# A change to a kernel

A Trainium2 kernel in raw Bass. Each change is traced through the code before it is run; then its result is given, and at the end why.

## The inputs

From the reference program:

~~~python
D_MODEL = 1024
BATCH = 1
SEQ = 512
DEPTH = 1
DEC_BATCH = 8
DEC_SEQ = 8
PAST_LEN = 1024
PAGE_SIZE = 128
GLA_HEADS = 4
GLA_DK = 64
GLA_DV = 128
GLA_GATE_RANK = 16
GLA_TAU = 16.0
GLA_CHUNK = 64
NSA_HEADS = 8
NSA_KV_HEADS = 2
NSA_GROUP = NSA_HEADS // NSA_KV_HEADS
NSA_HD = 64
CMP_LEN = 32
CMP_STRIDE = 16
SEL_BLOCK = 64
N_SEL = 8
WINDOW = 512
NSA_QBLOCK = 128
N_EXPERTS = 32
TOP_K = 4
D_EXPERT = 1024
SWIGLU_LIMIT = 7.0
SWIGLU_ALPHA = 1.702
MOE_BLOCK = 128
RMS_EPS = 1e-6
NEG_INF = -1e30
FORCE_SCORE = 1e4
GLA_QK_WIDTH = GLA_HEADS * GLA_DK
GLA_WIDTH = GLA_HEADS * GLA_DV
NSA_WIDTH = NSA_HEADS * NSA_HD
NSA_KV_WIDTH = 2 * NSA_KV_HEADS * NSA_HD
IN_SPLITS = (GLA_QK_WIDTH, GLA_QK_WIDTH, GLA_WIDTH, GLA_WIDTH, GLA_GATE_RANK,
             NSA_WIDTH, NSA_KV_WIDTH, NSA_KV_WIDTH, NSA_KV_WIDTH, 3 * NSA_HEADS)
D_IN = sum(IN_SPLITS)
MIX_WIDTH = GLA_WIDTH + NSA_WIDTH
kernel_name = "hymba_gla_nsa_moe_adaln_step"
~~~

The reference program's inputs, by name, type and shape:

~~~text
x_prompt: float32 [1, 512, 1024]
x_sample: float32 [8, 8, 1024]
c_prompt: float32 [1, 1024]
c_sample: float32 [8, 1024]
cache_cmp: float32 [1, 80, 128, 2, 2, 64]
cache_sel: float32 [1, 80, 128, 2, 2, 64]
state_win: float32 [1, 8, 512, 2, 2, 64]
state_gla: float32 [1, 8, 4, 64, 128]
page_table: int32 [8, 8]
w_ada: float32 [1, 1024, 6144]
b_ada: float32 [1, 6144]
g_mix: float32 [1, 1024]
g_ffn: float32 [1, 1024]
w_in: float32 [1, 1024, 2856]
w_a2: float32 [1, 16, 256]
b_a: float32 [1, 256]
g_gla: float32 [1, 128]
phi_pe: float32 [1, 2, 32, 64]
phi_w: float32 [1, 2, 2048, 64]
w_out: float32 [1, 1024, 1024]
w_router: float32 [1, 1024, 32]
b_router: float32 [1, 32]
w_gate: float32 [1, 32, 1024, 1024]
b_gate: float32 [1, 32, 1024]
w_up: float32 [1, 32, 1024, 1024]
b_up: float32 [1, 32, 1024]
w_down: float32 [1, 32, 1024, 1024]
b_down: float32 [1, 32, 1024]
g_final: float32 [1024]
~~~

## The kernel

This version passes the check below. Parts that the changes do not touch are left out, as marked.

~~~python
from contextlib import ExitStack
import numpy as np
import concourse.bass as bass
from concourse import mybir
F32 = mybir.dt.float32
F32R = mybir.dt.float32r
BF16 = mybir.dt.bfloat16
I32 = mybir.dt.int32
U32 = mybir.dt.uint32
ALU = mybir.AluOpType
ACT = mybir.ActivationFunctionType
AX = mybir.AxisListType
P = 128
D = 1024
KT = D // P
SEQ = 512
NSEQ, TS = 8, 8
NTOK = SEQ + NSEQ * TS
TILES = [(t * P, P) for t in range(SEQ // P)] + [(SEQ, NSEQ * TS)]
NT = len(TILES)
ST = NT - 1
PAST, PAGE = 1024, 128
GH, DK, DV, GRANK, CHUNK = 4, 64, 128, 16, 64
KVH, GRP, HD = 2, 4, 64
# ... lines 25 to 32 left out
C_NQ = C_GA + GRANK
C_KC, C_KS, C_KW = C_NQ + 512, C_NQ + 768, C_NQ + 1024
# ... lines 35 to 38 left out
GAPS = 16
NCMP_P = SEQ // GAPS - 1
NCMP_S = PAST // GAPS - 1
# ... lines 42 to 44 left out
    cols, parts, at = {}, [], 0
# ... lines 46 to 81 left out
CONST_COLS, CONST_ARRAY, N_CONST_A, N_CONST_B = constants()
class Core:
    def __init__(self, nc, ctx, io):
        self.nc, self.ctx, self.io = nc, ctx, io
# ... lines 86 to 88 left out
        self.top = 0
        self.sems, self.carried = [], []
    def sem(self, name, carry=False):
        s = self.nc.alloc_semaphore(name=name)
        (self.carried if carry else self.sems).append(s)
        return s
# ... lines 95 to 100 left out
    def take(self, words):
        at = self.top
        self.top += (words + 7) // 8 * 8
        return self.arena[:, at:at + words]
    def const(self, name):
        at, n = CONST_COLS[name]
        return self.consts[:, at:at + n]
class Stack:
    def __init__(self, core, at, end, tensor=None):
        self.tensor, self.at, self.end = core.arena if tensor is None else tensor, at, end
    def take(self, words):
        at = self.at
        self.at += (words + 7) // 8 * 8
        assert self.at <= self.end, (self.at, self.end)
        return self.tensor[:, at:at + words]
# ... lines 116 to 123 left out
    shape = list(ap.shape)
    return ap.unsqueeze(dim).to_broadcast(shape[:dim] + [n] + shape[dim:])
def project(core):
    nc, io, ps = core.nc, core.io, core.psum
    mod, proj, x, consts = core.mod, core.proj, core.x, core.consts
    ident = core.const("ident")
    own = Stack(core, core.z0, ARENA)
# ... lines 131 to 153 left out
    s_const, s_c, s_x, s_b, s_g = (core.sem(n) for n in ("const_in", "c_in", "x_in", "b_ada_in", "g_mix_in"))
# ... lines 155 to 163 left out
    core.s_const = s_const
    core.mod_d = nc.dram_tensor("modulation", [9, 6 * D], F32).ap()
    s_modout = core.sem("mod_out")
    with nc.Block() as block:
# ... lines 168 to 235 left out
        def _(dve):
# ... lines 237 to 247 left out
            for who in range(2):
                rows = P if who == 0 else TILES[ST][1]
                bank = 4 if who == 0 else 0
                for n in range(4):
                    dve.wait_ge(s_exps, 4 * who + n + 1)
                    dst = ada[0:rows, 2 * who + n // 2, (n % 2) * 512:(n % 2) * 512 + 512]
# ... lines 254 to 349 left out
def gla(core):
    nc, io, ps = core.nc, core.io, core.psum
    proj, feat, mix = core.proj, core.feat, core.mix
    ident = core.const("ident")
    own = Stack(core, core.z0, core.z1)
# ... lines 355 to 370 left out
    maskp = core.const("gla_p").bitcast(I32)
    masks = core.const("gla_s").bitcast(I32)
    s_in, s_out = core.sem("gla_in"), core.sem("gla_out")
    s_zero, s_ft, s_fa, s_fd = (core.sem(n) for n in ("gla_zeroed", "feat_ps", "feat_by_act", "feat_by_dve"))
    s_z, s_zc, s_l, s_cum, s_e, s_df, s_ke = (core.sem(n) for n in ("gate_ps", "gate_copied", "softplus", "cum_ready", "decays", "to_end", "end_decay"))
    s_qk, s_kend, s_ktp, s_kt = (core.sem(n) for n in ("qk_decayed", "kend_ready", "kt_ps", "kt_ready"))
    s_atp, s_att, s_u, s_s, s_o = (core.sem(n) for n in ("att_ps", "att_ready", "upd_ps", "state_ready", "o_ps"))
    s_kb, s_ub, s_sb = (core.sem(n) for n in ("kb_ready", "updb_ps", "stateb_ready"))
    s_osb, s_ssq, s_r4, s_er, s_mix = (core.sem(n) for n in ("o_copied", "o_sumsq", "o_rstd", "r_exp", "gla_mixed"))
# ... lines 380 to 385 stand in the diff
        return feat[64 * h:64 * h + 64, QN + e:QN + GRP:2, t0:t0 + n], q[:, 2 * h:2 * h + 2, 0:n]
    with nc.Block() as block:
        @block.sync
        def _(sp):
            sp.dma_start(scan, io["consts"][:, N_CONST_A + N_CONST_B:]).then_inc(s_in, 16)
            sp.dma_start(wa2[0:GRANK, :], io["w_a2"].rearrange("a r n -> (a r) n")).then_inc(s_in, 16)
            with nc.allow_non_contiguous_dma(reason="256 biases, one per partition"):
                sp.dma_start(ba, io["b_a"].rearrange("a (j p) -> p (a j)", j=2)).then_inc(s_in, 16)
# ... lines 394 to 399 stand in the diff
            for o, c in ((6, C_KC), (7, C_KS)):
                sp.dma_start(io[f"out_{o}"].rearrange("a b t c h d -> (a b t) (c h d)"),
                             proj[0:64, ST, c:c + 256]).then_inc(core.s_kvout, 16)
            for b in range(NSEQ):
                sp.dma_start(io["out_8"][0, b, SEQ - TS:SEQ].rearrange("t c h d -> t (c h d)"),
                             proj[TS * b:TS * b + TS, ST, C_KW:C_KW + 256]).then_inc(core.s_kvout, 16)
# ... lines 406 to 411 stand in the diff
            sp.dma_start(io["out_9"].rearrange("a b (j e) d v -> (a e d) (b j) v", e=2),
                         ss.rearrange("p b j v -> p (b j) v")).then_inc(s_out, 16)
            sp.wait_ge(s_out, 32)
            sp.wait_ge(core.s_kvout, core.n_kvout)
        @block.gpsimd
        def _(pool):
# ... lines 418 to 423 stand in the diff
                pj = proj[0:n, t, :]
                srcs = [pj[:, c:c + P] for c in (C_NQ, C_NQ + P, C_NQ + 2 * P, C_NQ + 3 * P,
# ... lines 426 to 430 left out
                for i, src in enumerate(srcs):
                    last = pe.transpose(ps[:, base + i // 4, (i % 4) * P:(i % 4) * P + n], src, ident[0:n, 0:n])
                    if i in (3, 7):
                        last.then_inc(s_ft, 1)
                pe.transpose(ps[0:GRANK, base + 2, 2 * P:2 * P + n], pj[:, C_GA:C_GA + GRANK],
                             ident[0:n, 0:n]).then_inc(s_ft, 1)
            pe.wait_ge(s_fa, 4 * NT)
            pe.wait_ge(s_fd, 3 * NT)
            pe.wait_ge(s_in, 80)
# ... lines 440 to 494 left out
        def _(act):
# ... lines 496 to 518 left out
            for t, (t0, n) in enumerate(TILES):
# ... lines 520 to 525 left out
                link(act.activation(r4[0:n, 1, t, :], r4[0:n, 0, t, :], ACT.Ln, scale=1.0 / DV,
                                    bias=core.const("eps")[0:n, :]))
                act.activation(r4[0:n, 1, t, :], r4[0:n, 1, t, :], ACT.Exp, scale=-0.5).then_inc(s_r4, 1)
        @block.vector
        def _(dve):
# ... lines 531 to 605 left out
            for b in range(NSEQ):
                if b >= 2:
                    dve.wait_ge(s_ub, b - 1)
                dve.tensor_scalar(kb[0:64, b % 2, :], kt[0:64, ST, :], core.const("seq_of")[0:64, b:b + 1], None,
                                  ALU.mult).then_inc(s_kb, 1)
                if b == 0:
                    finish_tile(ST - 1)
                if b >= 1:
                    dve.wait_ge(s_ub, b)
                    state_step(ss[:, b - 1], ss[:, b - 1], (b - 1) % 2, 8 + b - 1).then_inc(s_sb, 1)
# ... lines 616 to 621 stand in the diff
    own = Stack(core, core.z0, core.z1)
    NB = NCMP_S
    core.kc = own.take((NSEQ + 1) * NB).rearrange("p (s n) -> p s n", n=NB)
# ... lines 625 to 773 stand in the diff
    core.table = top.take(64).bitcast(I32)
    core.sel = top.take(4 * PAST // PAGE * 256).rearrange("p (u k n) -> p u k n", u=4, k=PAST // PAGE)
    core.win = core.proj[:, 0:ST, 0:SEQ // P * 256].rearrange("p u (k n) -> p u k n", k=SEQ // P)
    core.s_table = core.sem("table2_in", carry=True)
    core.s_sel = [core.sem(f"sel_in{i}", carry=True) for i in range(4)]
    core.s_win = [core.sem(f"old_win_in{i}", carry=True) for i in range(4)]
def load_past(core, eng, b):
    cache = core.io["cache_sel"].rearrange("a n t c h d -> (a n) t (c h d)")
    old_win = core.io["state_win"].rearrange("a b (k p) c h d -> (a b) p k (c h d)", p=P)
    for k in range(PAST // PAGE):
        at = b * PAST // PAGE + k
        page = eng.value_load(core.table[0:1, at:at + 1], min_val=0, max_val=cache.shape[0] - 1)
        eng.dma_start(core.sel[:, b % 4, k, :], cache[bass.ds(page, 1), :, :].rearrange("n t c -> (n t) c")
                      ).then_inc(core.s_sel[b % 4], 16)
    eng.dma_start(core.win[:, b % 4, :, :], old_win[b]).then_inc(core.s_win[b % 4], 16)
def prompt_attention(core):
    nc, io, ps = core.nc, core.io, core.psum
    proj, feat, mix, ident, kc, vc = core.proj, core.feat, core.mix, core.const("ident"), core.kc, core.vc
    own = Stack(core, core.z_att, core.z1)
    core.gates = own.take(NT * 24).rearrange("p (t n) -> p t n", t=NT)
    core.identb = own.take(P // 2).bitcast(BF16)
    core.maskb = own.take((P + 256 + 8 + 8 * NCMP_P) // 2).bitcast(BF16)
    core.z_samp = own.at
# ... lines 797 to 808 left out
    s_zero, s_prep, s_ge = core.sem("kz_zeroed"), core.sem("prompt_prep"), core.sem("gates_exp")
    s_scw, s_scs, s_scc = core.sem("win_scores"), core.sem("sel_scores"), core.sem("cmp_scores")
    s_mx, s_p = core.sem("max_ready"), core.sem("probs_ready")
    s_pt, s_pta, s_ptd, s_o, s_ou = (core.sem(n) for n in ("pT_ps", "pT_by_act", "pT_by_dve", "po_ps", "po_used"))
# ... lines 813 to 815 left out
    with nc.Block() as block:
        @block.gpsimd
        def _(pool):
            for h in range(KVH):
                rows = slice(64 * (1 - h), 64 * (1 - h) + 64)
                pool.memset(kz[rows, :, h, :], 0.0).then_inc(s_zero, 1)
                pool.memset(kzc[rows, h * NCMP_P:(h + 1) * NCMP_P], 0.0).then_inc(s_zero, 1)
            pool.wait_ge(core.s_table, 16)
            load_past(core, pool, 1)
            load_past(core, pool, 3)
        @block.sync
        def _(sp):
            sp.dma_start(core.table[0:1, 0:NSEQ * PAST // PAGE],
                         core.io["page_table"].rearrange("b n -> (b n)").unsqueeze(0)).then_inc(core.s_table, 16)
            sp.wait_ge(core.s_table, 16)
            load_past(core, sp, 0)
            load_past(core, sp, 2)
        def move_pT(eng, k, copy):
            u, r = divmod(k, NR)
            nb = u // GRP + 1
# ... lines 836 to 841 left out
        def _(act):
            act.activation(gates[:, 0:ST, :], proj[:, 0:ST, C_NG:C_NG + 24], ACT.Exp, scale=-1.0)
            act.activation(gates[0:64, ST, :], proj[0:64, ST, C_NG:C_NG + 24], ACT.Exp, scale=-1.0).then_inc(s_ge, 1)
            def exps(u):
                nk = (u // GRP + 1) * P
                act.wait_ge(s_mx, u + 1)
                for h in range(KVH):
                    act.activation(pc[:, u % 2, h, :], ps[:, 4, h * NCMP_P:(h + 1) * NCMP_P], ACT.Exp, scale=SC,
                                   bias=mx[:, u % 2, h:h + 1], accum_out=su[:, u % 2, h:h + 1])
                for b in range(2):
                    for h in range(KVH):
                        last = act.activation(pp[:, u % 2, b, h, 0:nk], ps[:, 2 * b + h, 0:nk], ACT.Exp, scale=SC,
                                              bias=mx[:, u % 2, 2 + 2 * b + h:3 + 2 * b + h],
# ... lines 855 to 864 left out
        def _(dve):
            link = linker(dve, s_dve)
            dve.wait_ge(s_zero, 4)
            for h in range(KVH):
                rows = slice(64 * h, 64 * h + 64)
# ... lines 870 to 873 left out
            at = 0
# ... lines 875 to 978 left out
def sample_attention(core):
    nc, io, ps = core.nc, core.io, core.psum
    proj, feat, mix, ident, kc, vc = core.proj, core.feat, core.mix, core.const("ident"), core.kc, core.vc
    gates, identb, maskb = core.gates, core.identb, core.maskb
    own = Stack(core, core.z_samp, core.z1 - 4 * PAST // PAGE * 256 - 64)
# ... lines 984 to 1005 left out
    number = {x: n for n, x in enumerate(rounds)}
    s_zero, s_q, s_gd, s_gr = (core.sem(n) for n in ("qs_zeroed", "qs_ready", "gates_out", "gate_rows_in"))
    s_tr, s_ea, s_ed = core.sem("tr_ps"), core.sem("tr_by_act"), core.sem("tr_by_dve")
# ... lines 1009 to 1014 left out
    def evacuate(eng, n, copy):
        kind, i, r = rounds[n]
        src = ps[:, T0 + n % 3, :]
        eng.wait_ge(s_tr, n + 1)
        if kind == "p":
            rows = 64 if r == 2 else P
            nb = 3 if r == 2 else 4
            return copy(pT[0:rows, 4 * r:4 * r + nb, :], src[0:rows, 0:nb * P].rearrange("p (k n) -> p k n", n=P))
        s, q = divmod(r, 3)
        if q < 2:
            return copy(kTs[:, s, q * 512:(q + 1) * 512], src)
        return copy(kTw[:, s, :], src)
    def by_act(n):
        return n % 2 == 0
    with nc.Block() as block:
        @block.sync
        def _(sp):
            sp.dma_start(gate_d, gates[0:R, ST, :]).then_inc(s_gd, 16)
            sp.wait_ge(s_gd, 16)
            for b in range(NSEQ):
                sp.dma_start(grow[64 * (b % 2):64 * (b % 2) + 64, b // 2, :],
                             gate_d[TS * b:TS * b + TS, :].rearrange("t (q b) -> q t b", b=3)).then_inc(s_gr, 16)
            for b in range(4, NSEQ, 2):
                sp.wait_ge(s_pv, (b - 4) // 2 + 1)
                load_past(core, sp, b)
            for u in range(2):
                sp.wait_ge(s_rout[u], 64 * NU // 2)
            sp.dma_start(mix[0:R, ST, 512:1024].rearrange("p (q d) -> p q d", d=HD),
                         nsa_d.rearrange("h g b t d -> (b t) (h g) d")).then_inc(s_back, 16)
            sp.wait_ge(s_back, 16)
        @block.gpsimd
        def _(pool):
            pool.memset(qs, 0.0).then_inc(s_zero, 1)
            pool.memset(pc, 0.0).then_inc(s_zero, 1)
            for i in range(NU):
                pool.wait_ge(s_res, i + 1)
                for s in range(2):
                    for h in range(KVH):
                        pool.dma_start(nsa_d[h, :, 2 * i + s, :, :],
                                       res[64 * s + 32 * h:64 * s + 32 * h + 32, i % 2, h * HD:(h + 1) * HD]
                                       ).then_inc(s_rout[i % 2], 16)
                if 2 * i + 5 < NSEQ:
                    pool.wait_ge(s_pv, i + 1)
                    load_past(core, pool, 2 * i + 5)
        @block.scalar
        def _(act):
            def copy(o, s):
                return act.activation(o, s, ACT.Copy)
            def turn(ns):
                for n in ns:
                    if by_act(n):
                        evacuate(act, n, copy).then_inc(s_ea, 1)
# ... lines 1067 to 1085 left out
            def turn(ns):
                for n in ns:
                    if not by_act(n):
                        evacuate(dve, n, dve.tensor_copy).then_inc(s_ed, 1)
# ... lines 1090 to 1147 left out
        def _(pe):
# ... lines 1149 to 1152 left out
            def evacuated(n):
                pe.wait_ge(s_ea, sum(by_act(x) for x in range(n + 1)))
                pe.wait_ge(s_ed, sum(not by_act(x) for x in range(n + 1)))
            def keys(i):
                for r in range(6):
# ... lines 1158 to 1165 left out
                    for k in range(4):
                        src = sel[:, b % 4, 4 * q + k, 0:P] if q < 2 else win[:, b % 4, k, 0:P]
                        last = pe.transpose(ps[:, T0 + n % 3, k * P:(k + 1) * P], src, ident)
                    last.then_inc(s_tr, 1)
            def scores(i):
# ... lines 1171 to 1176 left out
                def rows(s, bank, a, b, rhs, stop):
# ... lines 1178 to 1191 left out
            def weights(i):
# ... lines 1193 to 1210 left out
                for s in range(2):
                    b, c = 2 * i + s, slice(64 * s, 64 * s + 64)
                    def group(br, terms):
                        for k, (w, v) in enumerate(terms):
                            last = pe.matmul(ps[c, O, br * P:(br + 1) * P], w, v, start=(k == 0), stop=(k == len(terms) - 1))
                        return last
# ... lines 1217 to 1234 left out
def output_and_router(core):
    nc, io, ps = core.nc, core.io, core.psum
    x, mix, ident = core.x, core.mix, core.const("ident")
    own = Stack(core, core.pf, core.z1)
    core.gate2 = own.take(2 * D).rearrange("p (w n) -> p w n", w=2)
    core.blocks = own.take(NSLOT + 5).bitcast(I32)
    core.z_moe = own.at
# ... lines 1242 to 1269 left out
    filler = own.take(BLK * 2).bitcast(I32).rearrange("p (c w) -> p c w", w=2)
    zero = upper.take(D)
    bparts = upper.take(3 * 3 * D // 2).bitcast(BF16).rearrange("p (a n) -> p a n", a=3)
    core.h2_d = nc.dram_tensor("h2_rows", [NTOK + BLK, D], F32).ap()
    core.ffn_d = nc.dram_tensor("ffn_rows", [NTOK + BLK, D], F32).ap()
    core.slot_d = nc.dram_tensor("slot_rows", [NSLOT * BLK, 2], I32).ap()
    core.bias_d = nc.dram_tensor("bias_parts", [NE, 3, 3 * D], BF16).ap()
    (s_w, s_wo, s_b, s_rt, s_exp, s_exps, s_exd, s_mt, s_mta, s_mtd, s_yp, s_res, s_rs, s_h, s_hd, s_hd1, s_htp, s_ht, s_lp,
     s_lg, s_nv, s_ew, s_ohr, s_rk, s_cnt, s_slot, s_blk, s_fill, s_bp, s_bo, s_wb, s_tok, s_zero, s_zo) = (core.sem(n) for n in (
         "g_ffn_in", "w_out_in", "biases_in", "router_in", "prompt_mod_in", "sample_mod_in", "scales_ready", "mixT_ps",
         "mixT_by_act", "mixT_by_dve", "y_ps", "residual", "rstd2_ready", "h2_ready", "h2_out0", "h2_out1", "h2T_ps",
# ... lines 1281 to 1293 stand in the diff
                         ).then_inc(s_exp, 16)
            sp.dma_start(gate2[:, 0, :], core.mod_d[0:1, 5 * D:6 * D].to_broadcast([P, D])).then_inc(s_exp, 16)
            sp.dma_start(gffn, io["g_ffn"].to_broadcast([P, D])).then_inc(s_w, 16)
            for s in range(NSEQ):
                rows = slice(TS * s, TS * s + TS)
                sp.dma_start(ex[rows, 1, :, :].rearrange("p v n -> p (v n)"),
                             core.mod_d[1 + s:2 + s, 2 * D:5 * D].to_broadcast([TS, 3 * D])).then_inc(s_exps, 16)
                sp.dma_start(gate2[rows, 1, :], core.mod_d[1 + s:2 + s, 5 * D:6 * D].to_broadcast([TS, D])
                             ).then_inc(s_exps, 16)
            for i, name in enumerate(("b_gate", "b_up", "b_down")):
                sp.dma_start(b32[0:NE, i * D:(i + 1) * D], io[name][0]).then_inc(s_b, 16)
            sp.wait_ge(s_zero, 1)
# ... lines 1306 to 1322 left out
        def _(pool):
            link = linker(pool, s_pool)
            pool.memset(zero, 0.0).then_inc(s_zero, 1)
# ... lines 1326 to 1341 left out
            for t, (t0, n) in enumerate(TILES):
                for j in range(TOPK):
                    pool.indirect_dma_start(core.slot_d, bass.IndirectOffsetOnAxis(ap=slot[0:n, t, j:j + 1].bitcast(U32), axis=0),
                                            pair[0:n, t, j, :].bitcast(I32), None).then_inc(s_scat, 16)
            pool.wait_ge(s_scat, 16 * NT * TOPK)
# ... lines 1347 to 1401 left out
        def _(act):
            link = linker(act, s_act)
            for t, (t0, n) in enumerate(TILES):
                act.wait_ge(s_mt, t + 1)
                act.activation(mixT[:, 0:4, t0:t0 + n], ps[:, 2 * (t % 2), 0:4 * n].rearrange("p (k n) -> p k n", k=4),
                               ACT.Copy).then_inc(s_mta, 1)
            for t, (t0, n) in enumerate(TILES):
                act.wait_ge(s_res, t + 1)
                link(act.activation(junk[0:n, :], x[0:n, t, :], ACT.Square, accum_out=stat[0:n, t:t + 1]))
                link(act.activation(stat[0:n, NT + t:NT + t + 1], stat[0:n, t:t + 1], ACT.Ln,
                                    scale=1.0 / D, bias=core.const("eps")[0:n, :]))
                act.activation(stat[0:n, NT + t:NT + t + 1], stat[0:n, NT + t:NT + t + 1], ACT.Exp,
                               scale=-0.5).then_inc(s_rs, 1)
                act.wait_ge(s_htp, t + 1)
                act.activation(h2T[:, :, 0:n].rearrange("p (a k) n -> p a k n", a=2),
                               ps[:, 0:2, 0:4 * n].rearrange("p a (k n) -> p a k n", k=4), ACT.Copy).then_inc(s_ht, 1)
                act.wait_ge(s_nv, t + 1)
                act.activation(wt[0:n, t, :], v8[0:n, t, 0:TOPK], ACT.Exp, bias=nv0[0:n, t:t + 1],
                               accum_out=wsum[0:n, t:t + 1]).then_inc(s_ew, 1)
        @block.vector
        def _(dve):
            link = linker(dve, s_dve)
            link(dve.memset(ones, 1.0))
            dve.tensor_copy(beforeb, core.const("before"))
            dve.tensor_copy(onesb, bcast(core.const("one")[:, 0], 1, P))
            dve.tensor_copy(pair.bitcast(I32)[:, :, :, 0], bcast(core.const("token"), 2, TOPK)).then_inc(s_wb, 1)
            def scales(who, rows):
                dve.wait_ge(s_exps if who else s_exp, 32 * NSEQ if who else 32)
                dve.scalar_tensor_tensor(ex[0:rows, who, 2, :], ex[0:rows, who, 2, :], 1.0, gffn[0:rows, :], ALU.add, ALU.mult
                                         ).then_inc(s_exd, 1)
            for t, (t0, n) in enumerate(TILES):
                dve.wait_ge(s_mt, t + 1)
# ... lines 1434 to 1439 stand in the diff
                dve.wait_ge(s_lp, t + 1)
                dve.tensor_tensor(lg[0:n, t, :], ps[0:n, 2 + t % 2, 0:NE], br[0:n, :], ALU.add).then_inc(s_lg, 1)
# ... lines 1442 to 1450 left out
                with nc.allow_low_precision(reason="sums of 0 and 1 that are 0 or 1"):
# ... lines 1452 to 1456 left out
            for t, (t0, n) in enumerate(TILES):
# ... lines 1458 to 1468 left out
                dve.tensor_tensor(x[0:n, t, :], x[0:n, t, :], hh, ALU.add).then_inc(s_res, 1)
# ... lines 1470 to 1474 left out
                dve.tensor_tensor(hh, hh, ex[0:n, who, 1, :], ALU.add).then_inc(s_h, 1)
# ... lines 1476 to 1491 left out
            dve.tensor_copy(core.blocks[one, :], ek[one, :]).then_inc(s_blk, 1)
# ... lines 1493 to 1506 left out
    core.moe = Stack(core, 0, words, core.named("expert_buffers", core.z_moe, words))
# ... lines 1508 to 1516 left out
def experts(core):
    nc, ps = core.nc, core.psum
    blocks = core.blocks
# ... lines 1520 to 1524 left out
    own = core.moe
    ident, one = own.take(P), own.take(1)
    w, s_w = core.w, core.s_w
    bias = own.take(3 * D // 2).bitcast(BF16).rearrange("p (m n) -> p m n", m=3)
# ... lines 1529 to 1547 left out
    def landed(j, prev):
        half = j // 2 + (0 if prev is None else 4)
        number = j if prev is None else first_of(prev) + j
        return w[:, half % LANDING, QK * (j % 2):QK * (j % 2 + 1)], half, number
    def used_blocks(eng, n=4):
        return [eng.value_load(blocks[0:1, NSLOT + i:NSLOT + i + 1], min_val=NTOK * TOPK // BLK - i, max_val=NSLOT - i)
                for i in range(n)]
    with nc.Block() as block:
        @block.sync
        def _(sp):
# ... lines 1558 to 1577 left out
            for dst, name in ((ident, "ident"), (one, "one")):
                at, n = CONST_COLS[name]
# ... lines 1580 to 1673 left out
            def turn(src, sem):
                v = src.rearrange("s (p k) -> s k p", k=KT)
                for kt in range(KT):
                    last = pe.transpose(ps[:, TB + kt // 4, (kt % 4) * P:(kt % 4 + 1) * P], v[:, kt, :], ident)
                last.then_inc(sem, 1)
# ... lines 1679 to 1781 left out
        def _(dve):
            nb, nb1, nb2, _ = used_blocks(dve)
            dve.memset(ones, 1.0).then_inc(s_ones, 1)
            def rest_part(j, prev):
                v, _, number = landed(j, prev)
# ... lines 1787 to 1818 left out
            def step(k, prev, last=False):
                at = first_of(prev)
# ... lines 1821 to 1838 left out
def combine(core):
    nc, io = core.nc, core.io
    x, gate2 = core.x, core.gate2
    own = Stack(core, core.z_moe, ARENA)
# ... lines 1843 to 1846 left out
    s_gf, s_one, s_x, s_rs, s_o, s_out, s_act, s_dve = (core.sem(n) for n in (
        "g_final_in", "stat_filled", "x_final", "rstd3_ready", "out_ready", "out_stored", "act_p8", "dve_p8"))
    s_f = [core.sem(f"sums_in{t}") for t in range(NT)]
    with nc.Block() as block:
        @block.sync
        def _(sp):
            for t, (t0, n) in enumerate(TILES):
                sp.dma_start(f[0:n, t, :], core.ffn_d[t0:t0 + n, :]).then_inc(s_f[t], 16)
                if t == 0:
                    sp.dma_start(gfin, io["g_final"].unsqueeze(0).to_broadcast([P, D])).then_inc(s_gf, 16)
            for t, (t0, n) in enumerate(TILES):
                sp.wait_ge(s_o, t + 1)
                dst = io["out_0"][0, t0:t0 + n, :] if t < ST else io["out_1"].rearrange("b t d -> (b t) d")
                sp.dma_start(dst, out[0:n, t, :]).then_inc(s_out, 16)
            sp.wait_ge(s_out, 16 * NT)
        @block.scalar
        def _(act):
            link = linker(act, s_act)
            for t, (t0, n) in enumerate(TILES):
                act.wait_ge(s_x, t + 1)
                if t == 0:
                    act.wait_ge(s_one, 1)
                last = act.activation(junk[0:n, t % 2, :], x[0:n, t, :], ACT.Square, accum_out=stat[0:n, t:t + 1])
                if t < NT - 1:
                    link(last)
            link(last)
            link(act.activation(stat[:, NT:2 * NT], stat[:, 0:NT], ACT.Ln, scale=1.0 / D, bias=core.const("eps")))
            act.activation(stat[:, NT:2 * NT], stat[:, NT:2 * NT], ACT.Exp, scale=-0.5).then_inc(s_rs, 1)
        @block.vector
        def _(dve):
            link = linker(dve, s_dve)
            dve.memset(stat, 1.0).then_inc(s_one, 1)
            def finish(t):
                n = TILES[t][1]
                dve.scalar_tensor_tensor(out[0:n, t, :], x[0:n, t, :], stat[0:n, NT + t:NT + t + 1], gfin[0:n, :],
                                         ALU.mult, ALU.mult).then_inc(s_o, 1)
            for t, (t0, n) in enumerate(TILES):
                dve.wait_ge(s_f[t], 16)
                link(dve.tensor_tensor(f[0:n, t, :], f[0:n, t, :], gate2[0:n, int(t == ST), :], ALU.mult))
                dve.tensor_tensor(x[0:n, t, :], x[0:n, t, :], f[0:n, t, :], ALU.add).then_inc(s_x, 1)
            dve.wait_ge(s_gf, 16)
            dve.wait_ge(s_rs, 1)
            for t in range(NT):
                finish(t)
STAGES = [project, gla, compress, prompt_attention, sample_attention, output_and_router, experts, combine]
INPUTS = ["x_prompt", "x_sample", "c_prompt", "c_sample", "cache_cmp", "cache_sel", "state_win", "state_gla",
          "page_table", "w_ada", "b_ada", "g_mix", "g_ffn", "w_in", "w_a2", "b_a", "g_gla", "phi_pe", "phi_w", "w_out",
          "w_router", "b_router", "w_gate", "b_gate", "w_up", "b_up", "w_down", "b_down", "g_final"]
KV = (2, KVH, HD)
OUTPUTS = [(1, SEQ, D), (NSEQ, TS, D), (1, 1, SEQ) + KV, (1, 1, SEQ) + KV, (1, 1, SEQ) + KV, (1, 1, GH, DK, DV),
           (1, NSEQ, TS) + KV, (1, NSEQ, TS) + KV, (1, NSEQ, SEQ) + KV, (1, NSEQ, GH, DK, DV)]
ZONE = ARENA - 22464 - NT * D - NF * NTOK
def build(nc, io, stages=None):
    with ExitStack() as ctx:
# ... lines 1901 to 1906 stand in the diff
        core.proj = core.proj_flat.rearrange("p (t n) -> p t n", t=NT)
        core.z0, core.z1 = core.top, core.top + ZONE
        mixed = Stack(core, core.z1, ARENA)
        core.mix = mixed.take(NT * D).rearrange("p (t d) -> p t d", t=NT)
        core.feat = mixed.take(NF * NTOK).rearrange("p (i n) -> p i n", i=NF)
# ... lines 1912 to 1914 left out
def kernel(**inputs):
# ... lines 1916 to 1918 left out
    arrays, io = {}, {}
    for name in INPUTS:
        a = np.ascontiguousarray(inputs[name])
        arrays["in_" + name] = a
        io[name] = nc.dram_tensor("in_" + name, a.shape, mybir.dt.from_np(a.dtype), kind="ExternalInput").ap()
    arrays["consts"] = CONST_ARRAY
    io["consts"] = nc.dram_tensor("consts", CONST_ARRAY.shape, F32, kind="ExternalInput").ap()
    for i, shape in enumerate(OUTPUTS):
        io[f"out_{i}"] = nc.dram_tensor(f"out_{i}", shape, F32, kind="ExternalOutput").ap()
# ... lines 1928 to 1930 left out
~~~

## The check

Each version is built for the chip and then run in the instruction-level simulator with its race detector on. The run must end, and the outputs must be finite and agree with the reference within bounds. A version can fail by a data race, a semaphore race, a deadlock, NaN or inf, wrong values, a read of memory that it has not written, or a refusal by the build. The simulator fills memory that was never written with NaN and refuses most reads of bytes that still belong to an earlier tile.

## Change 1, to the kernel above

~~~diff
--- before.py
+++ after.py
@@ -380,6 +380,7 @@
     s_dve, s_act = core.sem("dve_p2"), core.sem("act_p2")
     core.s_kvout = core.sem("kv_stored")
     core.n_kvout = 0
+    page_buffers(core)
     BPB = 3
     def queries(bank, t0, n, h, e):
         q = ps[64 * e:64 * e + 64, bank, :].rearrange("p (i n) -> p i n", i=4)
@@ -394,6 +395,16 @@
             sp.dma_start(ggla, io["g_gla"].to_broadcast([P, DV])).then_inc(s_in, 16)
             sp.dma_start(ss, io["state_gla"].rearrange("a b (j e) d v -> (a e d) (b j) v", e=2)
                          .rearrange("p (b j) v -> p b j v", j=2)).then_inc(s_in, 16)
+            sp.dma_start(core.page_no[0:1, 0:2 * NTILE], io["page_table"].rearrange("b n -> (b n)").unsqueeze(0)
+                         ).then_inc(core.s_pageno, 16)
+            for h in range(KVH):
+                rows = slice(64 * h, 64 * h + 64)
+                for c in range(2):
+                    for u in range(2):
+                        sp.dma_start(core.phi[rows, c, :, 64 * u:64 * u + 64],
+                                     io["phi_w"][0, c, u * GAPS * HD:(u + 1) * GAPS * HD].rearrange("(l d) n -> d l n", d=HD)
+                                     ).then_inc(core.s_phi, 16)
+                sp.dma_start(core.pe_in[0:2 * CL, rows], io["phi_pe"].rearrange("a c l d -> (a c l) d")).then_inc(core.s_phi, 16)
             for o, c in ((2, C_KC), (3, C_KS), (4, C_KW)):
                 sp.dma_start(io[f"out_{o}"].rearrange("a b (t p) c h d -> p (a b t) (c h d)", p=P),
                              proj[:, 0:ST, c:c + 256]).then_inc(core.s_kvout, 16)
@@ -406,6 +417,9 @@
             sp.dma_start(io["out_8"][0, :, 0:SEQ - TS].rearrange("b t c h d -> b (t c h d)"),
                          io["state_win"][0, :, TS:SEQ].rearrange("b t c h d -> b (t c h d)")).then_inc(core.s_kvout, 16)
             core.n_kvout = 16 * (6 + NSEQ)
+            sp.wait_ge(core.s_pageno, 16)
+            for i, page in page_numbers(core, sp, 0, range(SLOTS // 2)):
+                load_page(core, sp, 0, i, page)
             sp.wait_ge(s_s, 1 + SEQ // CHUNK)
             sp.dma_start(io["out_5"].rearrange("a b (j e) d v -> (a b e d) j v", e=2), st[:, 0, :, :]).then_inc(s_out, 16)
             sp.wait_ge(s_sb, NSEQ)
@@ -418,6 +432,9 @@
             pool.memset(qd, 0.0).then_inc(s_zero, 1)
             pool.memset(att, 0.0).then_inc(s_zero, 1)
             pool.memset(qdb, 0.0).then_inc(s_zero, 1)
+            pool.wait_ge(core.s_pageno, 16)
+            for i, page in page_numbers(core, pool, 1, range(SLOTS // 2)):
+                load_page(core, pool, 1, i, page)
         @block.tensor
         def _(pe):
             for t, (t0, n) in enumerate(TILES):
@@ -616,6 +633,26 @@
             dve.wait_ge(s_ub, NSEQ)
             state_step(ss[:, NSEQ - 1], ss[:, NSEQ - 1], (NSEQ - 1) % 2, 8 + NSEQ - 1).then_inc(s_sb, 1)
             finish_tile(ST)
+CL = 2 * GAPS
+SLOTS = 8
+NTILE = NSEQ * PAST // (2 * PAGE)
+SUBS = PAST // GAPS
+def page_buffers(core):
+    own = Stack(core, 0, core.z_consts)
+    core.phi = own.take(2 * GAPS * P).rearrange("p (c l n) -> p c l n", c=2, l=GAPS)
+    early = own.take(SLOTS // 2 * 512).rearrange("p (u n) -> p u n", u=SLOTS // 2)
+    core.pages = [early[:, i, :] for i in range(SLOTS // 2)]
+    core.pe_in = own.take(P)
+    core.page_no = own.take(64).bitcast(I32)
+    core.s_phi, core.s_pageno = (core.sem(n, carry=True) for n in ("phi_in", "page_numbers_in"))
+    core.s_page = [core.sem(f"page_in{i}", carry=True) for i in range(SLOTS)]
+def page_numbers(core, eng, u, tiles):
+    return [(i, eng.value_load(core.page_no[0:1, 2 * i + u:2 * i + u + 1], min_val=0, max_val=core.io["cache_cmp"].shape[1] - 1))
+            for i in tiles]
+def load_page(core, eng, u, i, page):
+    cache = core.io["cache_cmp"].rearrange("a n t c h d -> (a n) t (c h d)")
+    eng.dma_start(core.pages[i % SLOTS][:, 256 * u:256 * u + 256],
+                  cache[bass.ds(page, 1), :, :].rearrange("n t c -> (n t) c")).then_inc(core.s_page[i % SLOTS], 16)
 def compress(core):
     nc, io, ps = core.nc, core.io, core.psum
     proj, ident = core.proj, core.const("ident")
@@ -625,149 +662,158 @@
     core.vc = own.take((NSEQ + 1) * P).rearrange("p (s n) -> p s n", n=P)
     kc, vc = core.kc, core.vc
     core.z_att = own.at
-    CL = 2 * GAPS
-    phi = own.take(2 * CL * P).rearrange("p (c l n) -> p c l n", c=2, l=CL)
-    RING = 2 * PAST // PAGE
-    rows = own.take(RING * 256).rearrange("p (u n) -> p u n", u=RING)
-    kvT = own.take(2 * 2 * PAST).rearrange("p (c s n) -> p c s n", c=2, s=2)
-    pe_in, peb = own.take(P), own.take(2)
-    vT = own.take(2 * NB).rearrange("p (s n) -> p s n", n=NB)
-    table = own.take(64).bitcast(I32)
-    NPG = NSEQ * PAST // PAGE
-    NGRP = 1 + NSEQ // 2
-    NP0 = SEQ // PAGE // 2
-    PAIRS = [(0, 0, q) for q in range(NP0)] + [(g, s, q) for g in range(1, NGRP) for s in range(2)
-                                               for q in range(PAST // PAGE // 2)]
-    PPG = RING // 2
-    UPTO = [NP0 + PPG * g for g in range(NGRP)]
-    def group(g):
-        return (NSEQ, 1, NCMP_P) if g == 0 else (2 * g - 2, 2, NCMP_S)
-    def starts(i):
-        g = PAIRS[i][0]
-        return g if g > 0 and i == UPTO[g - 1] + 1 else None
-    s_in, s_zero, s_pt = (core.sem(n) for n in ("phi_in", "phi_zeroed", "table_in"))
-    s_page = [core.sem(f"page_in{i}") for i in range(RING)]
-    s_tr, s_tra, s_trd, s_acc = (core.sem(n) for n in ("kvT_ps", "kvT_by_act", "kvT_by_dve", "cmp_ps"))
-    s_peT, s_pec, s_pebc = (core.sem(n) for n in ("peT_ps", "peT_ready", "pe_bias"))
-    s_kc, s_vt, s_vtp, s_vc = (core.sem(n) for n in ("kc_ready", "vT_ready", "vc_ps", "vc_ready"))
-    cache = io["cache_cmp"].rearrange("a n t c h d -> (a n) t (c h d)")
+    phi, pe_in = core.phi, core.pe_in
+    late = own.take(SLOTS // 2 * 512).rearrange("p (u n) -> p u n", u=SLOTS // 2)
+    core.pages = pages = core.pages + [late[:, i, :] for i in range(SLOTS // 2)]
+    HALF = NSEQ // 2
+    AT_P, AT_PE = HALF * PAST, HALF * PAST + SEQ
+    COLS = AT_PE + CL
+    SUB_P, SUB_PE = HALF * SUBS, HALF * SUBS + SEQ // GAPS
+    kvT = own.take(2 * COLS).rearrange("p (c n) -> p c n", c=2)
+    part = own.take(2 * 296).rearrange("p (c n) -> p c n", c=2)
+    whole = own.take(2 * 2 * 296).rearrange("p (u c n) -> p u c n", u=2, c=2)
+    vT = own.take((NSEQ + 1) * NB).rearrange("p (s n) -> p s n", n=NB)
+    ROUNDS = ([("prompt", c) for c in range(2)] + [("pe", 0)] + [("tile", i) for i in range(NTILE // 2)]
+              + [("tile", i) for i in range(NTILE // 2, NTILE // 2 + 4)] + [("v", 0), ("v", NSEQ)]
+              + [("tile", i) for i in range(NTILE // 2 + 4, NTILE)] + [("v", HALF)])
+    number = {x: n for n, x in enumerate(ROUNDS)}
+    FIRST = number[("tile", NTILE // 2)]
+    LAST = number[("v", HALF)]
+    s_tr, s_tra, s_trd = (core.sem(n) for n in ("rounds_ps", "rounds_by_act", "rounds_by_dve"))
+    s_acc, s_part, s_whole, s_kc, s_vt = (core.sem(n) for n in ("sums_ps", "other_half_moved", "halves_added", "kc_ready", "vT_ready"))
+    def evacuated(eng, n):
+        eng.wait_ge(s_tra if n % 2 == 0 else s_trd, n // 2 + 1)
+    def evacuate(eng, n, copy):
+        kind, i = ROUNDS[n]
+        src = ps[:, n % 4, :]
+        eng.wait_ge(s_tr, n + 1)
+        if kind == "prompt":
+            return copy(kvT[:, i, AT_P:AT_PE], src)
+        if kind == "pe":
+            return copy(kvT[:, :, AT_PE:COLS], src[:, 0:2 * CL].rearrange("p (c n) -> p c n", c=2))
+        if kind == "tile":
+            if n == FIRST or n == FIRST + 1:
+                eng.wait_ge(s_acc, 4)
+            at = (i % (NTILE // 2)) * 2 * PAGE
+            return copy(kvT[:, :, at:at + 2 * PAGE], src.rearrange("p (c n) -> p c n", c=2))
+        seqs, nb = (1, NCMP_P) if i == NSEQ else (HALF, NCMP_S)
+        return copy(vc[0:nb, i:i + seqs, :], src[0:nb, 0:seqs * P].rearrange("p (s n) -> p s n", n=P))
+    def subs(half):
+        return SUB_PE + 2 if half == 0 else HALF * SUBS
     with nc.Block() as block:
-        def results(act, g):
-            first, n, nb = group(g)
-            act.wait_ge(s_acc, g + 1)
-            if g == 0:
-                for c in range(2):
-                    last = act.activation(peb[:, c:c + 1], ps[:, 4 + 2 * c, nb:nb + 1], ACT.Copy)
-                last.then_inc(s_pebc, 1)
-                act.wait_ge(s_pebc, 1)
-            src = [ps[:, 4 + 2 * c + g % 2, 0:n * nb].rearrange("p (s n) -> p s n", n=nb) for c in range(2)]
-            act.activation(kc[:, first:first + n, 0:nb], src[0], ACT.Identity, bias=peb[:, 0:1]).then_inc(s_kc, 1)
-            if g > 0:
-                act.wait_ge(s_vtp, g)
-            act.activation(vT[:, 0:n, 0:nb], src[1], ACT.Identity, bias=peb[:, 1:2]).then_inc(s_vt, 1)
-        def kv_copy(eng, i, copy):
-            g, s, q = PAIRS[i]
-            if g > 0 and i < UPTO[g - 1] + 2:
-                eng.wait_ge(s_acc, g)
-            return copy(kvT[:, :, s, q * 2 * PAGE:(q + 1) * 2 * PAGE], ps[:, i % 4, :].rearrange("p (c n) -> p c n", c=2))
-        def v_out(dve, g):
-            first, n, nb = group(g)
-            dve.wait_ge(s_vtp, g + 1)
-            dve.tensor_copy(vc[0:nb, first:first + n, :],
-                            ps[0:nb, 6 + g % 2, 256:256 + n * P].rearrange("p (s n) -> p s n", n=P)).then_inc(s_vc, 1)
+        @block.sync
+        def _(sp):
+            for i0 in range(SLOTS // 2, NTILE, 4):
+                for i, page in page_numbers(core, sp, 0, range(i0, i0 + 4)):
+                    if i >= SLOTS:
+                        sp.wait_ge(s_tr, number[("tile", i - SLOTS)] + 1)
+                    load_page(core, sp, 0, i, page)
         @block.gpsimd
         def _(pool):
-            pool.memset(kvT[:, :, 1, CL:SEQ], 0.0).then_inc(s_zero, 1)
-            for h in range(KVH):
-                pool.wait_ge(s_zero, 1 + h)
-                pool.memset(phi[64 * h:64 * h + 64, :, :, 64 * (1 - h):64 * (1 - h) + 64], 0.0).then_inc(s_zero, 1)
+            for i0 in range(SLOTS // 2, NTILE, 4):
+                for i, page in page_numbers(core, pool, 1, range(i0, i0 + 4)):
+                    if i >= SLOTS:
+                        pool.wait_ge(s_tr, number[("tile", i - SLOTS)] + 1)
+                    load_page(core, pool, 1, i, page)
+        @block.tensor
+        def _(pe):
+            def turn(n):
+                kind, i = ROUNDS[n]
+                if n >= 4:
+                    evacuated(pe, n - 4)
+                out = ps[:, n % 4, :]
+                if kind == "prompt":
+                    for t in range(ST):
+                        last = pe.transpose(out[:, t * P:(t + 1) * P], proj[:, t, C_KC + i * P:C_KC + (i + 1) * P], ident)
+                elif kind == "pe":
+                    pe.wait_ge(core.s_phi, 160)
+                    last = pe.transpose(out[:, 0:2 * CL], pe_in[0:2 * CL, :], ident[0:2 * CL, 0:2 * CL])
+                elif kind == "tile":
+                    pe.wait_ge(core.s_page[i % SLOTS], 32 * (i // SLOTS + 1))
+                    for u in range(2):
+                        for c in range(2):
+                            last = pe.transpose(out[:, c * 256 + u * P:c * 256 + (u + 1) * P],
+                                                pages[i % SLOTS][:, 256 * u + c * P:256 * u + (c + 1) * P], ident)
+                else:
+                    pe.wait_ge(s_vt, {0: 1, NSEQ: 2, HALF: 3}[i])
+                    seqs, nb = (1, NCMP_P) if i == NSEQ else (HALF, NCMP_S)
+                    for s in range(seqs):
+                        last = pe.transpose(out[0:nb, s * P:(s + 1) * P], vT[:, i + s, 0:nb], ident)
+                last.then_inc(s_tr, 1)
+            def accumulate(half, upto):
+                pe.wait_ge(s_tra, (upto + 1) // 2)
+                pe.wait_ge(s_trd, upto // 2)
+                for c in range(2):
+                    for l in range(GAPS):
+                        for h in range(KVH):
+                            if half == 1 and l == 0:
+                                pe.wait_ge(s_whole, 2 * c + h + 1)
+                            rows = slice(64 * h, 64 * h + 64)
+                            last = pe.matmul(ps[:, 4 + 2 * c + h, 0:subs(half)], phi[rows, c, l, :],
+                                             kvT[rows, c, l:l + GAPS * (subs(half) - 1) + 1:GAPS],
+                                             start=(l == 0), stop=(l == GAPS - 1))
+                            if l == GAPS - 1:
+                                last.then_inc(s_acc, 1)
+            for n in range(FIRST):
+                turn(n)
+            accumulate(0, FIRST)
+            for n in range(FIRST, LAST):
+                turn(n)
+            accumulate(1, LAST)
+            turn(LAST)
         @block.scalar
         def _(act):
-            for h in range(KVH):
-                for c in range(2):
-                    act.dma_start(phi[64 * h:64 * h + 64, c, :, 64 * h:64 * h + 64],
-                                  io["phi_w"][0, c].rearrange("(l d) n -> d l n", d=HD)).then_inc(s_in, 16)
-                act.dma_start(pe_in[0:2 * CL, 64 * h:64 * h + 64],
-                              io["phi_pe"].rearrange("a c l d -> (a c l) d")).then_inc(s_in, 16)
-            for i in range(len(PAIRS)):
-                if i % 2 == 0:
-                    act.wait_ge(s_tr, i + 1)
-                    kv_copy(act, i, lambda o, s: act.activation(o, s, ACT.Copy)).then_inc(s_tra, 1)
-                if starts(i):
-                    results(act, starts(i) - 1)
-            results(act, NGRP - 1)
+            def copy(o, s):
+                return act.activation(o, s, ACT.Copy)
+            def move_half(half):
+                n = subs(half)
+                for g in range(4):
+                    c, h = divmod(g, 2)
+                    act.wait_ge(s_acc, 4 * half + g + 1)
+                    if half == 1:
+                        act.wait_ge(s_whole, 4)
+                    to, of = slice(64 * h, 64 * h + 64), slice(64 * (1 - h), 64 * (1 - h) + 64)
+                    act.activation(part[to, c, 0:n], ps[of, 4 + g, 0:n], ACT.Copy).then_inc(s_part, 1)
+            def finish(half):
+                for c, dst in enumerate((kc, vT)):
+                    act.wait_ge(s_whole, 4 * half + 2 * c + 2)
+                    if half == 0 and c == 0:
+                        act.wait_ge(s_whole, 4)
+                    pe_bias = whole[:, 0, c, SUB_PE:SUB_PE + 1]
+                    out = dst[:, HALF * half:HALF * (half + 1), 0:NCMP_S]
+                    blocks = whole[:, half, c, 0:HALF * SUBS].rearrange("p (s n) -> p s n", n=SUBS)[:, :, 0:NCMP_S]
+                    act.activation(out, blocks, ACT.Identity, bias=pe_bias).then_inc(s_vt if c else s_kc, 1)
+                    if half == 0:
+                        act.activation(dst[:, NSEQ, 0:NCMP_P], whole[:, 0, c, SUB_P:SUB_P + NCMP_P], ACT.Identity,
+                                       bias=pe_bias).then_inc(s_vt if c else s_kc, 1)
+            for n in range(0, FIRST, 2):
+                evacuate(act, n, copy).then_inc(s_tra, 1)
+            move_half(0)
+            finish(0)
+            for n in range(FIRST + FIRST % 2, LAST, 2):
+                evacuate(act, n, copy).then_inc(s_tra, 1)
+            move_half(1)
+            finish(1)
+            if LAST % 2 == 0:
+                evacuate(act, LAST, copy).then_inc(s_tra, 1)
         @block.vector
         def _(dve):
-            dve.wait_ge(s_peT, 1)
-            dve.tensor_copy(kvT[:, :, 1, 0:CL], ps[:, 5, 0:2 * CL].rearrange("p (c l) -> p c l", c=2)).then_inc(s_pec, 1)
-            for i in range(len(PAIRS)):
-                if i % 2 == 1:
-                    dve.wait_ge(s_tr, i + 1)
-                    kv_copy(dve, i, dve.tensor_copy).then_inc(s_trd, 1)
-                if starts(i):
-                    v_out(dve, starts(i) - 1)
-            v_out(dve, NGRP - 1)
-        @block.tensor
-        def _(pe):
-            def accumulate(g):
-                _, n, nb = group(g)
-                pe.wait_ge(s_tra, UPTO[g] // 2)
-                pe.wait_ge(s_trd, UPTO[g] // 2)
-                if g == 0:
-                    n = 2
-                    pe.wait_ge(s_pec, 1)
-                    pe.wait_ge(s_zero, 1 + KVH)
-                if g >= 2:
-                    pe.wait_ge(s_vt, g - 1)
-                    pe.wait_ge(s_vc, g - 1)
-                for c in range(2):
-                    for l in range(CL):
-                        last = pe.matmul(ps[:, 4 + 2 * c + g % 2, 0:n * nb].rearrange("p (s n) -> p s n", n=nb),
-                                         phi[:, c, l, :], kvT[:, c, 0:n, l:l + GAPS * (nb - 1) + 1:GAPS],
-                                         start=(l == 0), stop=(l == CL - 1))
-                last.then_inc(s_acc, 1)
-            def v_back(g):
-                _, n, nb = group(g)
-                pe.wait_ge(s_vt, g + 1)
-                for s in range(n):
-                    last = pe.transpose(ps[0:nb, 6 + g % 2, 256 + s * P:256 + (s + 1) * P], vT[:, s, 0:nb], ident)
-                last.then_inc(s_vtp, 1)
-            for i, (g, s, q) in enumerate(PAIRS):
-                if i >= 4:
-                    pe.wait_ge(s_tra if i % 2 == 0 else s_trd, (i - 4) // 2 + 1)
-                for u in range(2):
-                    k = 2 * (i - NP0) + u
-                    if g > 0:
-                        pe.wait_ge(s_page[k % RING], 16 * (k // RING + 1))
-                    for c in range(2):
-                        src = (rows[:, k % RING, c * P:(c + 1) * P] if g > 0
-                               else proj[:, 2 * q + u, C_KC + c * P:C_KC + (c + 1) * P])
-                        last = pe.transpose(ps[:, i % 4, c * 256 + u * P:c * 256 + (u + 1) * P], src, ident)
-                last.then_inc(s_tr, 1)
-                if i == 0:
-                    pe.wait_ge(s_in, 96)
-                    pe.transpose(ps[:, 5, 0:2 * CL], pe_in[0:2 * CL, :], ident[0:2 * CL, 0:2 * CL]).then_inc(s_peT, 1)
-                if i == UPTO[g] - 1:
-                    accumulate(g)
-                if starts(i):
-                    v_back(g - 1)
-            v_back(NGRP - 1)
-        @block.sync
-        def _(sp):
-            sp.dma_start(table[0:1, 0:NPG], io["page_table"].rearrange("b n -> (b n)").unsqueeze(0)).then_inc(s_pt, 16)
-            sp.wait_ge(s_pt, 16)
-            def load(k, u):
-                page = sp.value_load(table[0:1, bass.ds(k, 1)] if not isinstance(k, int) else table[0:1, k:k + 1],
-                                     min_val=0, max_val=cache.shape[0] - 1)
-                sp.dma_start(rows[:, u, :], cache[bass.ds(page, 1), :, :].rearrange("n t c -> (n t) c")
-                             ).then_inc(s_page[u], 16)
-            for u in range(RING):
-                load(u, u)
-            with sp.Fori(1, NPG // RING) as q:
-                for u in range(RING):
-                    if u % 2 == 0:
-                        sp.wait_ge(s_tr, NP0 + PPG * (q - 1) + u // 2 + 1)
-                    load(RING * q + u, u)
+            def add_halves(half):
+                n = subs(half)
+                for g in range(4):
+                    c, h = divmod(g, 2)
+                    dve.wait_ge(s_part, 4 * half + g + 1)
+                    rows = slice(64 * h, 64 * h + 64)
+                    dve.tensor_tensor(whole[rows, half, c, 0:n - 1], ps[rows, 4 + g, h:n - 1 + h],
+                                      part[rows, c, 1 - h:n - h], ALU.add).then_inc(s_whole, 1)
+            for n in range(1, FIRST, 2):
+                evacuate(dve, n, dve.tensor_copy).then_inc(s_trd, 1)
+            add_halves(0)
+            for n in range(FIRST + 1 - FIRST % 2, LAST, 2):
+                evacuate(dve, n, dve.tensor_copy).then_inc(s_trd, 1)
+            add_halves(1)
+            if LAST % 2 == 1:
+                evacuate(dve, LAST, dve.tensor_copy).then_inc(s_trd, 1)
 BIG = 1e28
 def past_buffers(core):
     top = Stack(core, core.z1 - 4 * PAST // PAGE * 256 - 64, core.z1)
@@ -1281,13 +1327,16 @@
          "h2T_ready", "logits_ps", "logits_ready", "neg_max", "weights_exp", "chosen", "ranks_ps", "ranks_read",
          "slots_ready", "blocks_ready", "filler_ready", "bias_parts", "bias_out", "bf16_consts", "fillers_out", "zero_ready", "zeros_out"))
     s_dve, s_act, s_pool = core.sem("dve_p6"), core.sem("act_p6"), core.sem("pool_p6")
-    s_scat = core.sem("slots_scattered")
+    s_scat, s_x = core.sem("slots_scattered"), core.sem("x_again_in")
     s_h2o = [s_hd, s_hd1]
     core.w, core.mats, core.s_w = expert_weights(core)
     with nc.Block() as block:
         @block.sync
         def _(sp):
             sp.dma_start(wout, io["w_out"].rearrange("a (p k) n -> (a p) k n", k=KT)).then_inc(s_wo, 16)
+            for t, (t0, n) in enumerate(TILES):
+                src = io["x_prompt"][0, t0:t0 + n, :] if t < ST else io["x_sample"].rearrange("b t d -> (b t) d")
+                sp.dma_start(x[0:n, t, :], src).then_inc(s_x, 16)
             sp.dma_start(wr, io["w_router"].rearrange("a (p k) n -> (a p) k n", k=KT)).then_inc(s_rt, 16)
             sp.dma_start(br, io["b_router"].to_broadcast([P, NE])).then_inc(s_rt, 16)
             sp.dma_start(ex[:, 0, :, :].rearrange("p v n -> p (v n)"), core.mod_d[0:1, 2 * D:5 * D].to_broadcast([P, 3 * D])
@@ -1434,6 +1483,7 @@
                 dve.tensor_copy(mixT[:, 4:8, t0:t0 + n],
                                 ps[:, 2 * (t % 2) + 1, 0:4 * n].rearrange("p (k n) -> p k n", k=4)).then_inc(s_mtd, 1)
             dve.wait_ge(s_w, 16)
+            dve.wait_ge(s_x, 16 * NT)
             scales(0, P)
             def choose(t):
                 n = TILES[t][1]
@@ -1901,6 +1951,7 @@
         core = Core(nc, ctx, io)
         core.x = core.take(NT * D).rearrange("p (t d) -> p t d", t=NT)
         core.mod = core.take(3 * 512).rearrange("p (b n) -> p b n", b=3)
+        core.z_consts = core.top
         core.consts = core.take(N_CONST_A + N_CONST_B)
         core.pf = core.top
         core.proj_flat = core.take(NT * DIN)
~~~

### Trace

1. Hunks in order.
- gla calls `page_buffers(core)`.
- gla's sync queue gains `page_no`, eight `phi` and two `pe_in` loads (`s_pageno`, `s_phi`), then tile half 0 of slots 0-3. gpsimd gains half 1 of slots 0-3 (`s_page`).
- New globals `CL`, `SLOTS`, `NTILE`, `SUBS`, and buffers laid over words 0 to `core.z_consts`.
- compress is rewritten: rounds in banks 0-3, sums in banks 4-7, `part`, `whole`, `vT`, and semaphores `s_tr`, `s_tra`, `s_trd`, `s_acc`, `s_part`, `s_whole`, `s_kc`, `s_vt`.
- output_and_router reloads `x` on `s_x`, and vector waits 16*NT.
- build records `z_consts`.

2. Space. `x` takes 5*1024 = 5120 words and `mod` 1536, so `z_consts` = 6656. The overlay takes phi 2*16*128 = 4096, early 4*512 = 2048, pe_in 128 and page_no 64, which is 6336 words. The `Stack` assertion holds and `consts` is untouched.
In compress the new zone use is kc 568, vc 1152, late 2048, kvT 2*4640 = 9280, part 592, whole 1184 and vT 568: 15392 words. The old layout came to 18432, so the zone shrinks.

3. Who still needs the overlaid bytes? Printed gla and compress lines use neither `x` nor `mod`. Modulation is later read from `core.mod_d`. `x` is next needed for the residual, and all compress work on the overlay is over by then. The five reload DMAs give 80 on `s_x`, and `dve.wait_ge(s_x, 16 * NT)` asks for exactly 80 before the first printed `x` add. Scalar reads `x` only after `s_res`. The last tile is loaded for 64 rows, and only `0:n` is read. Whether project rewrote `x` in place is in omitted lines; nothing printed suggests it.

4. Do the new gla loads disturb its counts? `s_in` still has scan, wa2, ba, ggla and ss: 5*16 = 80, matching `pe.wait_ge(s_in, 80)`. `s_kvout` keeps its own total. Both page queues wait `s_pageno` 16 before `value_load`. `core.pages` has four entries at that time and `i` is 0..3. The new semaphores are carried, so sync's loads may finish after the block, as sync's on `s_sel` may too.

5. Slot reuse. NTILE = 8*1024/256 = 32, and indices 2i+u reach 63 of 64. Each tile is one DMA from sync and one from gpsimd, 32 counts together. Tile 0 needs 32, tile 8 needs 64, tile 31 (slot 7) needs 128. Could a tile 8 increment stand in for half of tile 0? Its load waits `s_tr >= number[tile 0] + 1` = 4, signalled by PE only after waiting for both halves of tile 0. The last reuse, tile 31, waits for tile 23. No count mixes two generations. Late slots 4-7 lie over gla scratch, but are loaded only in the next block, after gla's printed final DMA waits.

6. Rounds: 0 and 1 prompt, 2 pe, 3-18 tiles 0-15, 19-22 tiles 16-19, 23 v0, 24 v8, 25-36 tiles 20-31, 37 v4. FIRST = 19, LAST = 37. Even rounds go to scalar, odd to vector.
`accumulate(0, 19)` waits 10 and 9: ten even rounds to 18, nine odd to 17. `accumulate(1, 37)` waits 19 and 18, also complete.
A bank is refilled after `evacuated(n - 4)`: round 4 waits scalar 1, round 20 waits scalar 9 (round 16), round 37 waits vector 17 (round 33). These are the right evacuations.

7. Is all of kvT written before the first sums? Tiles fill 0..4095, prompt 4096..4607, pe 4608..4639. The moving operand has 290 columns; for l=15 its last index is 15+16*289 = 4639. Half 1 has 256 columns ending at 4095. Thus no NaN is read, and the removed zeroing of old kvT and phi has no remaining reader. Overwrites begin at vector's round 19 and scalar's round 20, both behind `s_acc >= 4`.

8. Arithmetic. phi's stationary columns hold u=0 in 0-63 and u=1 in 64-127. For h=0, `part[0:64]` gets the u=1 rows, and vector adds PSUM `[0:n-1]` to part `[1:n]`: A[j]+B[j+1]. For h=1, part gets the u=0 rows; vector adds PSUM u=1 `[1:n]` to part `[0:n-1]`, the same sum. Rows agree with head order. The pe bias is sub 288 plus 289, stored at `whole[..., 288]`, inside the 289 columns written. Prompt blocks 256..286 give 31, and each sequence takes 63 of its 64 subs, leaving out the one crossing into the next sequence.

9. PSUM legality. An output is 290 fp32 = 1160 bytes, within a bank. The Trainium skill's PSUM page says different row tiles must not write one bank at once: rows 0-63 use banks 4 and 6, rows 64-127 banks 5 and 7, hence no clash. Each start/stop group has its own bank. Vector's add has one PSUM and one SBUF input, which the page permits; scalar reads PSUM and writes SBUF fp32 at starts 0 or 64.

10. Bank collisions. Scalar reads bank 4+g after `s_acc >= 4*half+g+1`; vector reads it after the matching `s_part`, so those two reads are ordered. PE writes half 1 into bank 4+g only after `s_whole >= 2*c+h+1`, which follows vector's read and through it scalar's. Meanwhile turns touch banks 0-3. Part is overwritten only after `s_whole >= 4`, which protects vector's first-half reads.

11. Could the queues lock? PE finishes 0-18 and the sums. Scalar then does move and finish; vector adds in step, then takes round 19. PE round 23 needs `s_vt` 1 and round 24 needs 2; scalar produces both in `finish(0)`, before its round 20. Besides `s_acc` 4, already met in its move, round 20 needs only `s_tr` 21. At the end scalar evacuates 36, moves half 1, vector reaches `s_whole` 8, scalar sets `s_vt` 3, PE runs 37, and vector evacuates it because 37 is odd. Every wait has an earlier producer.

12. Results. v rounds write vc slots 0-3, 8 and 4-7. kc and vT are written for 0-3, 8 and 4-7, with blocks 63 and 31. Four v transposes fill 512 columns. Scalar's `whole` reads wait through `s_whole` 2/4 and 6/8, so there is no unsignalled same-engine dependency: vector made the operand, scalar reads it.

13. Build side: at most four page values are held per list, and the passing code holds comparable numbers of `value_load` results; the Trainium skill does not say what the builder's register limit is. Semaphores grow by ten carried, with compress's own falling by many.

14. Forecast. No certain or possible fault was found in the printed lines. The riskiest new access is placing phi and pages over `x`, closed by the reload and `dve.wait_ge(s_x, 16 * NT)`; next is overwriting kvT, closed by `eng.wait_ge(s_acc, 4)`. Remaining doubt lies in omitted readers of `x` or `mod` and in register handling. The version is expected to pass.

Verdict before the run: it passes the check (chance of passing: 86 in 100).

### Result

The version failed with a semaphore race.

~~~text
SemaphoreRace: SP (I-1347) increments semaphore 135:page_in0 from 16 to 32 and is not ordered after Pool (I-2050)'s wait for it >= 16, which can be met by Pool (I-1415) (incremented it to 16) and also by this update: on hardware the wait may pass after either.
~~~

## Trying a fix

Pool's wait I-2050 asks `page_in0` for 16. Pool's own I-1415 supplied that count, but SP's I-1347, taking it from 16 to 32, could meet the wait too and is ordered after neither the wait nor I-1415. The change set this off in `load_page`: SP and Pool fill the two halves of a slot and both increment `core.s_page[i % SLOTS]`. No printed Pool line waits on it. PE's wait for 32 tells both halves landed, but 16 names neither. A repair needs one semaphore per queue and slot, in all eight slots. `s_sel` and `s_win` already have one queue per semaphore, and ordering SP behind Pool would serialise the queues.

~~~diff
--- before.py
+++ after.py
@@ -646,5 +646,5 @@
     core.page_no = own.take(64).bitcast(I32)
     core.s_phi, core.s_pageno = (core.sem(n, carry=True) for n in ("phi_in", "page_numbers_in"))
-    core.s_page = [core.sem(f"page_in{i}", carry=True) for i in range(SLOTS)]
+    core.s_page = [[core.sem(f"page_in{u}_{i}", carry=True) for i in range(SLOTS)] for u in range(2)]
 def page_numbers(core, eng, u, tiles):
     return [(i, eng.value_load(core.page_no[0:1, 2 * i + u:2 * i + u + 1], min_val=0, max_val=core.io["cache_cmp"].shape[1] - 1))
@@ -653,5 +653,5 @@
     cache = core.io["cache_cmp"].rearrange("a n t c h d -> (a n) t (c h d)")
     eng.dma_start(core.pages[i % SLOTS][:, 256 * u:256 * u + 256],
-                  cache[bass.ds(page, 1), :, :].rearrange("n t c -> (n t) c")).then_inc(core.s_page[i % SLOTS], 16)
+                  cache[bass.ds(page, 1), :, :].rearrange("n t c -> (n t) c")).then_inc(core.s_page[u][i % SLOTS], 16)
 def compress(core):
     nc, io, ps = core.nc, core.io, core.psum
@@ -730,5 +730,6 @@
                     last = pe.transpose(out[:, 0:2 * CL], pe_in[0:2 * CL, :], ident[0:2 * CL, 0:2 * CL])
                 elif kind == "tile":
-                    pe.wait_ge(core.s_page[i % SLOTS], 32 * (i // SLOTS + 1))
+                    for u in range(2):
+                        pe.wait_ge(core.s_page[u][i % SLOTS], 16 * (i // SLOTS + 1))
                     for u in range(2):
                         for c in range(2):
~~~

Each page semaphore now has one issuing queue, so a count of 16 on Pool's can come only from Pool's first load of that slot. PE waits for both halves: 16 for tile 0, 32 for tile 8, 64 for tile 31. A slot's next load still follows `s_tr`, hence both PE waits. Eight more carried semaphores are a small risk, since left-out lines decide their release; a later fault in compress may have been hidden. Chance of passing: 80 in 100.

The patched version passed the check.

The run confirms that giving each queue its own page semaphore clears the race, and that no later fault that this check finds was hidden behind it; the patched version was not run on a chip. The source of Pool's wait stays open. The patch cures the fault, orders nothing extra and keeps both queues loading, at the price of eight more semaphores. The printed code shows no other page count to mend. The try's "A repair needs one semaphore per queue and slot" is too strong: issuing both halves of a slot from one queue, as sync alone issued the page loads before the change, would also leave each semaphore with one issuer.

## Why change 1 failed

For a wait for at least a count, an increment that it did not count, and that could meet it in place of one that it counted, is safe only when ordered after the wait or after the increments that it counted. Two queues with nothing between them give neither order.

Before the change, sync alone issued the page loads of `compress`, and each `s_page[u]` had that one issuer.

PE's wait for 32 needed both loads in full, so the tile read was sound. The message says that on hardware the Pool wait may pass after either increment; what that would damage depends on what the wait guards, which is not printed, and is not run.

The trace in hindsight. Step 5 went wrong. It asked whether "a tile 8 increment" could stand in for half of tile 0, and closed with "No count mixes two generations". That holds for PE's 32, but it tested only generations of a slot and not the two issuers inside one generation. It noted "32 counts together" and took a shared total as enough because the one printed consumer waits for it.

The printed contrast was in `load_past`: sync calls it for even `b` and gpsimd for odd `b`, so each `core.s_sel[b % 4]` belongs to one queue. The Trainium skill's page on DMA bandwidth and descriptors warns that two DMAs in flight on one semaphore make intermediate values ambiguous, and asks for one semaphore per in-flight slot; the patched version goes further and gives each half of a slot its own.

Step 14 was false in its forecast of a pass and in finding no possible fault: it ranked the overlay over `x` as the riskiest access and never weighed the shared semaphores.

To carry over. When a change lets two DMA queues raise one semaphore, check every wait on it, including one that no printed line shows, and not only the consumer that waits for the total. An increment that the wait does not count, and that could meet it in place of one that it counts, must be ordered after the wait or after the increments that it counts. A semaphore for each queue keeps the other queue's increments out of that question.
